# A change to a kernel

A Trainium2 kernel in raw Bass. Each change is traced through the code before it is run; then its result is given, and at the end why.

## The inputs

From the reference program:

~~~python
D_MODEL = 1024
BATCH = 1
SEQ = 512
DEPTH = 2
N_A_LAYERS = DEPTH // 2
N_B_LAYERS = DEPTH - N_A_LAYERS
EPS = 1e-6
A_HEADS = 8
A_DK = 128
A_DV = 256
A_QK_W = A_HEADS * A_DK
A_V_W = A_HEADS * A_DV
A_CONV_CH = 2 * A_QK_W + A_V_W
A_IN_W = A_CONV_CH + A_V_W + 2 * A_HEADS
CONV_W = 4
CHUNK = 64
B_Q_HEADS = 32
B_KV_HEADS = 4
B_GROUP = B_Q_HEADS // B_KV_HEADS
B_HD = 64
B_W = B_Q_HEADS * B_HD
B_KV_W = B_KV_HEADS * B_HD
WINDOW = 128
BLOCK = 128
N_BUCKETS = 32
MAX_DIST = 128
N_MIXERS = 2
POOL_WINDOWS = (2, 4, 8, 16)
N_POOL_GROUPS = len(POOL_WINDOWS)
POOL_GROUP_DIM = D_MODEL // N_POOL_GROUPS
CONV_KERNEL = 31
D_FF = ((8 * D_MODEL // 3 + 255) // 256) * 256
RMS_EPS = 1e-6
LN_EPS = 1e-5
FFN_RESIDUAL_WEIGHT = 0.5
N_POOL_LAYERS = len(range(0, DEPTH, N_MIXERS))
N_CONV_LAYERS = len(range(1, DEPTH, N_MIXERS))
_drawn_inputs = setup_inputs
def setup_inputs(seed=0):
    out = dict(first_inputs(seed))
    for name, value in second_inputs(seed + 1).items():
        if name != "x":
            out[name + "_2"] = value
    return out
def setup_inputs(seed=0):
    import zlib
    import numpy as np
    out = dict(_drawn_inputs(seed))
    spreads = {}
    factors = {'a_norm': 2.756,
     'a_o_gain': 4.891,
     'kv_norm': 8.0,
     'k_gain': 8.0,
     'b_norm': 8.0,
     'b_q_gain': 8.0,
     'b_sinks': 64.0,
     'pool_b_2': 200.0,
     'conv_b_pw1_2': 200.0,
     'conv_b_dw_2': 200.0,
     'conv_ln_b_2': 200.0,
     'conv_b_pw2_2': 200.0,
     'norm_g_2': 8.0,
     'ffn_w_in_2': 4.272,
     'ffn_w_out_2': 4.262,
     'pool_w_2': 2.956,
     'pool_scale_2': 32.184,
     'conv_w_pw1_2': 35.339,
     'conv_w_dw_2': 35.662,
     'conv_ln_g_2': 64.0,
     'conv_w_pw2_2': 26.998}
    for name, (base, spread) in spreads.items():
        noise = np.random.default_rng([zlib.crc32(name.encode()), seed]).standard_normal(out[name].shape)
        drawn = base * np.exp(spread * noise) if base else spread * noise
        out[name] = __import__('jax').numpy.asarray(drawn.astype(out[name].dtype))
    for name, factor in factors.items():
        out[name] = (out[name] * factor).astype(out[name].dtype)
    return out
~~~

## The kernel

This version passes the check below. Parts that the changes do not touch are left out, as marked.

~~~python
import math
from contextlib import ExitStack
import numpy as np
import concourse.bass as bass
from concourse import mybir
F32 = mybir.dt.float32
F32R = mybir.dt.float32r
ACT = mybir.ActivationFunctionType
ALU = mybir.AluOpType
P = 128
D = 1024
T = 512
# ... lines 13 to 47 left out
TILES = A_TILES + "II" + B_TILES
T_KV = len(A_TILES)
T_B = T_KV + 2
T_FF = [len(TILES)]
# ... lines 52 to 54 left out
T_FF.append(len(TILES))
TILES += FF_TILES
T_FF.append(len(TILES))
# ... lines 58 to 62 left out
T_FF.append(len(TILES))
TILES += FF_TILES
CHUNKS = {"I": 2, "O": 8, "F": 8, "P": 8}
def weight_slots():
    slots, last = [], 1
    for t in range(len(TILES)):
        first = next((x for x in T_FF if x <= t < x + len(FF_ORDER)), None)
# ... lines 70 to 79 left out
        last = slots[-1]
# ... lines 81 to 84 left out
CHUNK_CREDIT, SPLIT_CREDIT, IN_CREDIT, OUT_CREDIT = 1, 2, 4, 8
def chunks_before(t):
    return sum(CHUNKS[k] for k in TILES[:t])
def in_before(t):
    return 2 * TILES[:t].count("I") + 8 * TILES[:t].count("F")
# ... lines 90 to 108 left out
    def wait(self, eng, name, i=0):
        eng.wait_ge(self.sem, i * self.n + (self.n + self.pos[name] + 1))
    def before(self, eng, name, i=0):
# ... lines 112 to 135 left out
def build(nc, x, a_norm, a_w_in, a_conv, a_A_log, a_dt_bias, a_o_gain, a_w_out, kv_norm, w_kv,
# ... lines 137 to 140 left out
    with ctx:
# ... lines 142 to 279 left out
        in_free = sem("in_free")
# ... lines 281 to 323 left out
        def round_tile(act, t, i=None, period=0):
            act.wait_ge(raw_loaded[t % 2], at(lambda u: 16 * (u // 2 + 1), t, i, period))
            if t >= 2 or i is not None:
                act.wait_ge(chunk_done, at(lambda u: chunks_before(u - 1) + CHUNK_CREDIT, t, i, period))
            nc.scalar.activation(w_hi[:, weight_slot(t)], w_raw[:, t % 2], ACT.Copy).then_inc(hi_done, 1)
        def split_tile(dve, t, i=None, period=0):
            dve.wait_ge(hi_done, at(lambda u: u + 1, t, i, period))
            nc.vector.tensor_tensor(w_lo[:, weight_slot(t)], w_raw[:, t % 2], w_hi[:, weight_slot(t)].bitcast(F32),
                                    ALU.subtract).then_inc(lo_done, 1)
        def arriving(pe, h_from, wh, wl, banks, read=None, behind={}):
            for k in range(KC):
                pe.wait_ge(h_ready, h_from + k + 1)
                for c in range(2):
# ... lines 337 to 342 left out
                    elif c == 1 and read is not None:
# ... lines 344 to 353 left out
        def pe_tile(pe, t, i=None, period=0, h_from=None, all_free=False, between=None, read=None, behind={}):
# ... lines 355 to 357 left out
            if kind == "I":
                bank = 2 * ((in_before(t) // 2) % 2)
                pe.wait_ge(in_free, at(in_before, t, i, period) + (IN_CREDIT if all_free else IN_CREDIT - 2))
# ... lines 361 to 398 left out
        def in_all_free(eng, t, i=None, period=0):
            eng.wait_ge(in_free, at(in_before, t, i, period) + IN_CREDIT)
# ... lines 401 to 491 left out
        def act_h(act, q, after={}):
# ... lines 493 to 497 left out
        def act_gained(act, m, q, t, gain, last=None, before_last=None):
            for n in range(KC):
# ... lines 500 to 503 left out
                if n == KC - 1 and last is not None and m != POOL_STAT:
                    round_tile(act, last)
# ... lines 506 to 660 left out
            gates_dve.done("be", v.tensor_tensor(g["beta_exp"][:], g["beta_exp"][:], g["beta"][:], ALU.mult))
# ... lines 662 to 665 left out
        def pe_filler(pe, tiles, i=None, period=0, h_from=None):
            def parts():
                for u in tiles:
                    pe.wait_ge(lo_done, at(lambda w: w + 1 + SPLIT_CREDIT, u, i, period))
                    wh, wl = w_hi[:, weight_slot(u)], w_lo[:, weight_slot(u)]
                    if h_from is not None and u == tiles[0]:
                        pe.wait_ge(in_free, in_before(u) + IN_CREDIT - 2)
# ... lines 673 to 676 left out
                    if TILES[u] == "F":
                        pe.wait_ge(pair_ready, pairs_before(u) + 1)
                        buf = pairs_before(u) % 2
                        for n in range(8):
                            pe.wait_ge(in_free, in_before(u) + (n - 1 + IN_CREDIT))
# ... lines 682 to 690 left out
                    for c in range(2):
                        pe.wait_ge(in_free, at(in_before, u, i, period) + (c - 1 + IN_CREDIT))
# ... lines 693 to 850 left out
        def act_take_q(act, c, i):
# ... lines 852 to 858 left out
            elif not isinstance(i, int):
                n_dve.before(act, f"cv{c + 6}{TAPS - 1}", i)
            nc.scalar.activation(conv_in[:, c % 2, TAPS - 1:], ps[:, c % 2], ACT.Copy).then_inc(in_free, 1)
# ... lines 862 to 864 left out
        def act_a_first(act):
            n_act.begin(act, n_act.n)
            round_tile(act, 1)
            for c in (0, 1):
                act_take_q(act, c, -1)
            round_tile(act, 2)
# ... lines 871 to 873 left out
            round_tile(act, 3)
# ... lines 875 to 879 left out
            round_tile(act, 4)
# ... lines 881 to 884 left out
        def act_a(act, i):
            fn = nc.scalar.activation
            last, held = last_pair(i), held_pair(i)
            def take_z(c):
                t, r, period = a_tile_at(c // 2, i)
                wait_chunk(act, t, c % 2, r, period)
                fn(z_gate[:, c], ps[:, c % 2], ACT.Silu).then_inc(in_free, 1)
# ... lines 892 to 894 left out
            def rounded(k):
                if last:
                    k = {1: None, 2: 2, 3: 3, 4: None, 5: 4, 6: 5, 7: None}[k]
                    if k is not None:
                        round_tile(act, T_KV - 6 + k)
                elif held and k >= 6:
                    if k == 6:
                        round_tile(act, *a_tile_at(0, i + 1))
                else:
                    round_tile(act, *a_tile_at(k, i))
# ... lines 905 to 955 left out
            for c in range(TC):
# ... lines 957 to 963 left out
                elif c == 2:
# ... lines 965 to 997 left out
            if last:
                round_tile(act, T_KV)
            else:
                round_tile(act, *a_tile_at(1 if held else 0, i + 1))
# ... lines 1002 to 1007 left out
        def dve_tap(dve, c, j, i, n=None):
            v = nc.vector
            if j == 0:
# ... lines 1011 to 1014 left out
                dve.wait_ge(in_free, at(in_before, t, r, period) + (2 + IN_CREDIT))
# ... lines 1016 to 1028 left out
        def dve_a_first(dve):
# ... lines 1030 to 1033 left out
            split_tile(dve, 1)
            dve.wait_ge(conv_pad, 1)
            convolved(0)
            split_tile(dve, 2)
            dve_gates(dve)
            convolved(2)
            split_tile(dve, 3)
# ... lines 1041 to 1043 left out
            split_tile(dve, 4)
            convolved(6)
        def dve_a(dve, i):
# ... lines 1047 to 1052 left out
            def split(k):
                if last:
                    k = {1: None, 2: 2, 3: 3, 4: None, 5: 4, 6: 5, 7: None}[k]
                    if k is not None:
                        split_tile(dve, T_KV - 6 + k)
                elif held and k >= 6:
                    if k == 6:
                        split_tile(dve, *a_tile_at(0, i + 1))
                else:
                    split_tile(dve, *a_tile_at(k, i))
            def held_adds(n):
                if last and n >= 0:
                    t = T_KV - 4 + n // 8
                    wait_chunk(dve, t, n % 8)
                    dve.wait_ge(in_free, in_before(t) + n % 8 + IN_CREDIT)
                    v.tensor_tensor(xT[:, n % 8], xT[:, n % 8], ps[:, n % 2], ALU.add).then_inc(in_free, 1)
# ... lines 1069 to 1111 left out
            for l in lv:
# ... lines 1113 to 1116 left out
                elif l == 2:
# ... lines 1118 to 1125 left out
                elif l == 2 and not last:
# ... lines 1127 to 1166 left out
            for a in heads:
                t, r, period = a_tile_at(a, i)
                for d in range(2):
                    dve.wait_ge(in_free, at(in_before, t, r, period) + (d + 1 + IN_CREDIT))
# ... lines 1171 to 1193 left out
            if held:
                split_tile(dve, *a_tile_at(1, i + 1))
# ... lines 1196 to 1202 left out
            if last:
                add_chunks(dve, t, range(4, 8), r, period)
                split_tile(dve, T_KV)
# ... lines 1206 to 1216 left out
            split_tile(dve, 4 + NA, i, NA)
            add_chunks(dve, t + 1, range(4, 8), r, period)
        NB = 2 * len("IIO")
# ... lines 1220 to 1285 left out
        def act_kv(act):
            fn = nc.scalar.activation
            round_tile(act, T_B)
            for c in range(2):
                act.wait_ge(in_free, in_before(T_KV) + c + 1 + IN_CREDIT)
# ... lines 1291 to 1295 left out
            round_tile(act, T_B + 1)
# ... lines 1297 to 1302 left out
            round_tile(act, T_B + 2)
# ... lines 1304 to 1315 left out
        def dve_kv(dve):
# ... lines 1317 to 1321 left out
            split_tile(dve, T_KV + 1)
            dve_widen(dve, 1)
            dve_copied(dve, 1)
            def taken(c):
                wait_chunk(dve, T_KV + c // 2, c % 2)
                v.tensor_tensor(kvf[:, c], ps[:, c], n_rstd[:], ALU.mult).then_inc(in_free, 1)
            taken(0)
            taken(1)
            split_tile(dve, T_B)
# ... lines 1331 to 1338 left out
            split_tile(dve, T_B + 1)
# ... lines 1340 to 1353 left out
            split_tile(dve, T_B + 2)
# ... lines 1355 to 1360 left out
        def b_out_tile(j, pp):
            return (T_B + 4 + 3 * pp, j) if pp == 0 or not last_step(j, pp) else (T_FF[0] - 1, None)
        def last_step(j, pp):
            return isinstance(j, int) and 2 * j + pp == B_STEPS - 1
        def held_step(j, pp):
            return isinstance(j, int) and 2 * j + pp == B_STEPS - 2
        T_HELD = T_FF[0] - 2
        def pe_q_squares(pe, j, pp, bank=2):
# ... lines 1369 to 1373 left out
        def pe_b(pe, j, pp):
# ... lines 1375 to 1377 left out
            fill = pe_filler(pe, (T_HELD,)) if last else pe_filler(pe, (T_B + 2 + 3 * pp, T_B + 3 + 3 * pp), j, NB)
# ... lines 1379 to 1393 left out
            def turn(b):
# ... lines 1395 to 1399 left out
                else:
                    if last:
                        out_all_free(pe, T_FF[0] - 1)
                    elif pp == 0:
                        out_all_free(pe, T_B + 2, j, NB)
                    else:
                        out_all_free(pe, T_B + 2 + 3, j, NB)
# ... lines 1407 to 1417 left out
                        lo = B_HD * odd
                        ins = mm(ps[lo:lo + B_HD, 6 + b // 2, (b % 2) * 256:(b % 2) * 256 + 256], v_cur[:, b - half],
                                 probs_T[:, b % 2, half, odd::2, :], start=half == 0, stop=half == n - 1)
                m(f"pv{b}", ins)
            scores(0)
            fill(2 if last else 4)
            scores(1)
            fill(4)
            turn(0)
            scores(2)
            fill(3 if last else 4)
            values(0)
            turn(1)
            scores(3)
            fill(4)
            values(1)
            turn(2)
            fill(3)
            values(2)
            if last:
                in_all_free(pe, T_FF[0])
                pe_warm(2, 0)
            fill(2)
            turn(3)
            if not last:
                pe_q_squares(pe, j, pp)
            fill(3)
            if last:
                pe_warm(1, 0)
            values(3)
            if last:
                pe_warm(2, 0)
            else:
                fill(8)
                fill(0)
            t, i = b_out_tile(j, pp)
            if not held_step(j, pp):
                pe_tile(pe, t, i, NB)
        def act_q_take(act, c, t, i, j, pp):
            wait_chunk(act, t, c, i, NB)
            q_act.done(f"sq{c}{pp}", nc.scalar.activation(q_sq[:, c], ps[:, c], ACT.Square))
            nc.scalar.activation(q_cur[:, 1 - pp, c], ps[:, c], ACT.Copy).then_inc(in_free, 1)
        def act_z_take(act, c, t, i, pp):
            wait_chunk(act, t, c, i, NB)
            nc.scalar.activation(zb_gate[:, 1 - pp, c], ps[:, c], ACT.Silu).then_inc(in_free, 1)
        def act_q_hi(act, j, pp):
            b_pe.wait(act, f"S3{pp}", j)
            for c in range(2):
                q_act.wait(act, f"sq{c}{pp}", j)
                q_act.done(f"hi{c}{pp}", nc.scalar.activation(q_hi[:, pp, c], q_sq[:, c], ACT.Copy))
        def act_q_root(act, j, pp, bank=2, meanwhile=None):
            for c in range(2):
                q_pe.wait(act, f"ss{c}{pp}", j)
                q_act.done(f"ln{c}{pp}", nc.scalar.activation(q_sq[:, c], ps[:, bank + c], ACT.Ln, bias=eps[:, 0:1], scale=1.0 / B_HD))
            if meanwhile is not None:
                meanwhile()
            for c in range(2):
                q_act.wait(act, f"ln{c}{pp}", j)
                q_act.done(f"rq{c}{pp}", nc.scalar.activation(q_sq[:, c], q_sq[:, c], ACT.Exp, scale=-0.5))
        def act_group(act, j):
            if not isinstance(j, int) or j:
                b_pe.wait(act, "pv31", j - 1)
            b_act.done("kc1", nc.scalar.activation(
                k_cur[:], k_rev[:, bass.ds(j, 1), :].rearrange("p o t -> p (o t)"), ACT.Copy))
            b_act.done("vc1", nc.scalar.activation(
                v_cur[:], v_rev[:, :, bass.ds(j, 1), :].rearrange("p q o d -> p q (o d)"), ACT.Copy))
        def act_b(act, j, pp):
            fn = nc.scalar.activation
            t = T_B + 2 + 3 * pp
            last = last_step(j, pp)
            m = lambda name, ins: b_act.done(f"{name}{pp}", ins)
            def exps(b):
                b_dve.wait(act, f"neg{b}{pp}", j)
                for hh in range(4):
                    p = probs[:, b % 2, hh, 0:width(b)]
                    ins = fn(p, p, ACT.Exp, bias=small["neg"][:, b % 2, hh:hh + 1], accum_out=small["sum"][:, b % 2, hh:hh + 1])
                m(f"ex{b}", ins)
                b_dve.wait(act, f"sd{b}{pp}", j)
                m(f"se{b}", fn(small["sinke"][:, b % 2], small["sinkd"][:, b % 2], ACT.Exp))
            def copy(b):
# ... lines 1498 to 1504 stand in the diff
            exps(2)
            if not last:
                act_q_take(act, 0, t, j, j, pp)
            copy(1)
            exps(3)
            if not last:
                act_q_take(act, 1, t, j, j, pp)
                act_q_hi(act, j, pp)
            copy(2)
            if last:
                round_tile(act, T_FF[0])
            else:
                round_tile(act, t + 2, j, NB)
            copy(3)
            def operand():
                for c in range(2):
                    b_dve.wait(act, f"gt{c}{pp}", j)
                    fn(a_hi[:, pp, c], zb_gate[:, pp, c], ACT.Copy).then_inc(a_hi_ready, 1)
            if last:
                operand()
            else:
                act_q_root(act, j, pp, meanwhile=operand)
                act_z_take(act, 0, t + 1, j, pp)
# ... lines 1528 to 1534 stand in the diff
                q_dve.done(f"lo{c}{pp}", nc.vector.tensor_tensor(q_lo[:, c], q_sq[:, c], q_hi[:, pp, c].bitcast(F32), ALU.subtract))
        def dve_q_scale(dve, j, pp):
            for c in range(2):
                q_act.wait(dve, f"rq{c}{pp}", j)
                q = q_cur[:, 1 - pp, c]
                q_dve.done(f"nq{c}{pp}", nc.vector.scalar_tensor_tensor(q, q, col("q_gain", 0), q_sq[:, c],
                                                                        ALU.mult, ALU.mult))
        def dve_b(dve, j, pp):
            v = nc.vector
            t = T_B + 2 + 3 * pp
            last = last_step(j, pp)
            m = lambda name, ins: b_dve.done(f"{name}{pp}", ins)
            own = lambda name: b_dve.wait(dve, f"{name}{pp}", j)
            sink = sinks[:, bass.ds(j * 8 + 4 * pp, 4)]
            def tops(b):
                b_pe.wait(dve, f"S{b}{pp}", j)
                if b == 0:
                    dve.wait_ge(bias_loaded[pp], j * 16 + 16)
                w, r = width(b), {k: x[:, b % 2] for k, x in small.items()}
                m(f"sk{b}", v.tensor_scalar(r["sink"], sink, 1.0, None, ALU.mult))
                for hh in range(4):
                    o = (hh // 2) * 256
                    ins = v.tensor_tensor_reduce(
                        out=probs[:, b % 2, hh, 0:w], in0=ps[:, 2 + hh % 2, o:o + w],
                        in1=bias_cur[:, pp, hh, 0:w], scale=1.0, scalar=-3.0e38, op0=ALU.add, op1=ALU.max,
                        accum_out=r["max"][:, hh:hh + 1])
                m(f"add{b}", ins)
                own(f"add{b}")
                m(f"top{b}", v.tensor_tensor(r["top"], r["max"], r["sink"], ALU.max))
                own(f"top{b}")
                m(f"neg{b}", v.tensor_scalar(r["neg"], r["top"], -1.0, None, ALU.mult))
                m(f"sd{b}", v.tensor_tensor(r["sinkd"], r["sink"], r["top"], ALU.subtract))
            def norms(b):
                w, r = width(b), {k: x[:, b % 2] for k, x in small.items()}
                b_act.wait(dve, f"se{b}{pp}", j)
                m(f"dn{b}", v.tensor_tensor(r["den"], r["sum"], r["sinke"], ALU.add))
                own(f"dn{b}")
                m(f"ri{b}", v.reciprocal(r["inv"], r["den"]))
                own(f"ri{b}")
                p = probs[:, b % 2, :, 0:w]
                m(f"pn{b}", v.tensor_tensor(p, p, r["inv"].rearrange("p (h o) -> p h o", o=1).to_broadcast([P, 4, w]),
                                            ALU.mult))
            def copy(b):
                b_pe.wait(dve, f"pt{b}{pp}", j)
                m(f"pd{b}", v.tensor_copy(probs_T[:, b % 2, 1].rearrange("p h q -> p (h q)"), ps[:, 5]))
            def held_adds(*ns):
                for n in ns if last else ():
                    wait_chunk(dve, T_HELD, n)
                    v.tensor_tensor(xT[:, n], xT[:, n], ps[:, n % 2], ALU.add).then_inc(in_free, 1)
            tops(0)
            held_adds(0)
# ... lines 1586 to 1592 stand in the diff
            norms(1)
            held_adds(3)
            copy(1)
            tops(3)
            held_adds(4)
            norms(2)
            held_adds(5)
            copy(2)
            norms(3)
            held_adds(6, 7)
            if last:
                split_tile(dve, T_FF[0])
            else:
                dve_q_lo(dve, j, pp)
            copy(3)
            if not last:
                split_tile(dve, t + 2, j, NB)
            b_pe.wait(dve, f"pv3{pp}", j)
            for c in range(2):
                o = ps[:, 6:8].rearrange("p k (b c q) -> p c k b q", b=2, c=2)[:, c]
                z = zb_gate[:, pp, c].rearrange("p (k b q) -> p k b q", k=2, b=2)
                m(f"gt{c}", v.tensor_tensor(z, z, o, ALU.mult))
            t_out, i = b_out_tile(j, pp)
            dve_pair(dve, t_out, zb_gate[:, pp], i, NB)
            if not last:
# ... lines 1618 to 1626 stand in the diff
        f_silu, f_gated = sem("f_silu"), sem("f_gated")
        band_stored, band_loaded = sem("band_stored"), sem("band_loaded")
        MIX = (1, 5, 6, 2, 3, 7, 4)
        MIX_EARLY, MIX_LATE = (1, 2, 5), (6, 3, 7, 4)
        HS_ORDER = MIX_EARLY + MIX_LATE
        RING = 10
        MIX_TILES = 2 * (FF_STEPS - PLAIN)
        PER_FF = 7 * MIX_TILES
        mix_sum = {x: sem(f"mix_sum{x}") for x in (5, 6, 7, 3)}
        mix_hi, mix_lo, mix_done = sem("mix_hi"), sem("mix_lo"), sem("mix_done")
        mix_copied, mix_joined = sem("mix_copied"), sem("mix_joined")
        mix_silu, mix_hidden = sem("mix_silu"), sem("mix_hidden")
        pair_half = sem("pair_half")
        hs_made, hs_summed, hs_hi, hs_lo = sem("hs_made"), sem("hs_summed"), sem("hs_hi"), sem("hs_lo")
        SNAPS, JOINS, SILUS, HIDDENS = ("p1", "p5", "u2"), ("c11", "c12", "c22"), ("s0", "s22", "s21"), ("h0", "h22", "h21")
        def step_tile(f, s, u):
            return T_FF[f] + FF_ORDER.index((u, s))
        def mixed_at(s, u):
            return 2 * (s - PLAIN) + "gu".index(u)
        def mixed_before(f, s, u):
            return f * MIX_TILES + mixed_at(s, u)
        def quarters_before(f, s, u, x):
            return f * PER_FF + 7 * mixed_at(s, u) + MIX.index(x)
        def pe_order():
            order = []
            for s in range(PLAIN, FF_STEPS):
                for u in "gu":
                    order += [(s, u, 1), (s, u, 5)]
                    if u == "u":
                        order.append((s, "g", 4))
                    elif s % 2 == 0 and s > PLAIN:
                        order.append((s - 1, "u", 4))
                    order += [(s, u, x) for x in (6, 2, 3, 7)]
                    if u == "u" and s % 2 == 0:
                        order.append((s, u, 4))
            return order
        PE_ORDER = pe_order()
        assert len(PE_ORDER) == PER_FF
        def multiplied(eng, f, s, u, x):
            eng.wait_ge(mix_done, f * PER_FF + PE_ORDER.index((s, u, x)) + 1)
        def pair_chunks(f, r):
            return chunks_before(end_of(f)) - 8 * (FF_PAIRS - 1 - r)
        def pair_outs(f, r):
            return out_before(end_of(f)) - 8 * (FF_PAIRS - 1 - r)
        def corner(t, r, c):
            raw = w_raw[:, t % 2].rearrange("p (j k i n) -> p j i k n", j=2, i=2, n=P)
            return raw[:, c, r]
        def mix_weight(t, x):
            return {1: lambda: corner(t, 0, 0), 2: lambda: corner(t, 0, 1), 5: lambda: mix_s1, 6: lambda: mix_s2,
                    7: lambda: corner(t, 1, 0), 3: lambda: corner(t, 0, 1), 4: lambda: corner(t, 1, 1)}[x]()
        def mix_slot(f, s, u, x):
            k = (quarters_before(0, s, u, x)) % RING
            both = wg[:, k] if k < 7 else wu[:, k - 7]
            return [both[:, h].rearrange("p (k n) -> p k n", n=P) for h in range(2)]
        def mix_input(x):
            return mix_early[:, MIX_EARLY.index(x)] if x in MIX_EARLY else mix_late[:, MIX_LATE.index(x)]
        def bank_of(u, x):
            b = {1: 0 if u == "g" else 2, 5: 3, 2: 1}[{6: 1, 7: 1, 4: 1, 3: 5}.get(x, x)]
            return ps[:, b, 0:HT]
        def pe_mix(pe, f, s, u, *xs):
            for x in xs:
                i = mixed_before(f, s, u)
                pe.wait_ge(mix_lo, quarters_before(f, s, u, x) + 1)
                if s == PLAIN:
                    pe.wait_ge(hs_lo, 7 * f + HS_ORDER.index(x) + 1)
                if x == 1:
                    if s == PLAIN and u == "g":
                        in_all_free(pe, step_tile(f, s, u))
                    elif s > PLAIN and u == "g":
                        pe.wait_ge(mix_silu, 3 * (i // 2 - 1) + 3)
                    elif s > PLAIN:
                        pe.wait_ge(mix_hidden, 3 * (i // 2 - 1) + 3)
                elif x == 5 and mixed_at(s, u):
                    pe.wait_ge(mix_joined, 3 * (i - 1) + 2)
                elif x == 2 and mixed_at(s, u):
                    pe.wait_ge(mix_joined, 3 * (i - 1) + 1)
                elif x == 6:
                    pe.wait_ge(mix_copied, 3 * i + 1)
                elif x == 3:
                    pe.wait_ge(mix_copied, 3 * i + 2)
                elif x == 7:
                    pe.wait_ge(mix_copied, 3 * i + 3)
                elif x == 4:
# ... lines 1710 to 1717 left out
        def pe_half(pe, f, r, h, *ns):
# ... lines 1719 to 1723 left out
            for n in ns:
# ... lines 1725 to 1727 left out
                elif h == 0:
# ... lines 1729 to 1736 left out
                elif n == 7:
# ... lines 1738 to 1744 left out
        def pe_ff(pe, f, m, q):
            t = T_FF[f]
# ... lines 1747 to 1779 left out
        def ff_silu(act, f, s, c):
            act.wait_ge(in_free, in_before(step_tile(f, s, "g")) + (c + 1 + IN_CREDIT))
# ... lines 1782 to 1784 left out
        def high_half(act, f, s, d):
            if s < PLAIN:
                act.wait_ge(in_free, in_before(step_tile(f, s, "u")) + (d + 1 + IN_CREDIT))
            else:
# ... lines 1789 to 1791 left out
                elif d == 0 and s % 2:
                    act.wait_ge(pair_half, FF_PAIRS * f + (s - 1) // 2)
                elif d == 0:
# ... lines 1795 to 1805 left out
        def quarter_high(act, f, s, u, *xs):
# ... lines 1807 to 1809 left out
            for x in xs:
# ... lines 1811 to 1817 left out
                elif j >= 4:
# ... lines 1819 to 1821 left out
        def copy(act, f, s, u, name):
# ... lines 1823 to 1827 left out
            elif s > PLAIN:
# ... lines 1829 to 1843 left out
        def round_out(act, f, s):
# ... lines 1845 to 1850 left out
            elif s % 2:
# ... lines 1852 to 1896 left out
        def act_ff(act, f, m):
            t = T_FF[f]
# ... lines 1899 to 1901 left out
            round_tile(act, t + 2)
# ... lines 1903 to 1905 left out
            round_tile(act, t + 3)
# ... lines 1907 to 1909 left out
            round_tile(act, t + 4)
# ... lines 1911 to 1940 left out
        def round_after(act, f):
            act.wait_ge(pair_half, FF_PAIRS * (f + 1))
            round_tile(act, end_of(f) + 1)
# ... lines 1944 to 1951 left out
        def hs_sum(dve, f, x):
# ... lines 1953 to 1956 left out
            elif x == 5:
                dve.wait_ge(hs_summed, 4 * f + 1)
                out, a, b = hs_a[:, :, right], hs_a[:, :, right], hs_a[:, :, left]
            elif x == 6:
# ... lines 1961 to 1971 left out
        def ff_scale(dve, f, s, c):
            t = step_tile(f, s, "g")
            wait_chunk(dve, t, c)
            nc.vector.tensor_tensor(f_gate[:, c], ps[:, c], n_rstd[:], ALU.mult).then_inc(in_free, 1)
# ... lines 1976 to 1978 left out
        def ff_product(dve, f, s, c):
# ... lines 1980 to 1983 left out
            nc.vector.tensor_tensor(f_hid[:, c], f_gate[:, c], ps[:, 2 + c], ALU.mult).then_inc(in_free, 1)
# ... lines 1985 to 2006 left out
        def quarter_sum(dve, f, s, u, *xs):
# ... lines 2008 to 2010 left out
            for x in xs:
# ... lines 2012 to 2015 left out
                elif x == 6:
# ... lines 2017 to 2021 left out
                elif x == 7:
# ... lines 2023 to 2043 left out
        def hidden(dve, f, s, name):
# ... lines 2045 to 2049 left out
            elif name == "h22":
# ... lines 2051 to 2131 left out
        def dve_ff(dve, f, m, gain, ending):
            t = T_FF[f]
            split_tile(dve, t + 1)
            dve_widen(dve, m)
            split_tile(dve, t + 2)
# ... lines 2137 to 2147 left out
            split_tile(dve, t + 3)
# ... lines 2149 to 2154 left out
            split_tile(dve, t + 4)
# ... lines 2156 to 2222 left out
            dve.sem_inc(in_free, 2 * MIX_TILES)
            ending(end_of(f))
        def dve_ff_next(dve, q, gain):
            def ending(end):
                def add(n):
                    if n == 5:
                        split_tile(dve, end + 1)
# ... lines 2230 to 2321 left out
        def act_pool(act, q):
            act_root(act, POOL_STAT, bank=4)
            for g in range(4):
                act_pool_out(act, g)
                if g == 2:
                    round_tile(act, T_POOL + 1)
        def dve_pool(dve, q, gain):
# ... lines 2329 to 2336 left out
            def add(n):
# ... lines 2338 to 2341 left out
                if n == 1:
                    split_tile(dve, T_POOL + 1)
# ... lines 2344 to 2372 left out
        def pe_conv(pe, m, q):
# ... lines 2374 to 2376 left out
            with pe.Fori(0, KC // 2 - 1) as i:
                t = T_PW1 + NC
                pe_tile(pe, t, i, NC, between=lambda: pe.wait_ge(in_free, at(in_before, t, i, NC) + IN_CREDIT))
# ... lines 2380 to 2383 left out
            for n in range(KC):
# ... lines 2385 to 2388 left out
                elif n == KC - 2:
# ... lines 2390 to 2451 left out
        def act_glu(act, base, i=None):
            t = T_PW1 + base
            if i is not None:
                round_tile(act, t + 1, i, NC)
            round_tile(act, t + 2, i, NC)
# ... lines 2457 to 2461 left out
        def act_conv(act, m):
# ... lines 2463 to 2466 left out
            for n in range(KC):
# ... lines 2468 to 2470 left out
                elif n < 2:
# ... lines 2472 to 2488 left out
            round_tile(act, T_PW2 + 1)
# ... lines 2490 to 2494 left out
            for s in (2, 3):
# ... lines 2496 to 2498 left out
                round_tile(act, T_PW2 + s)
            round_tile(act, T_PW2 + 4)
        def dve_glu(dve, base, i=None):
            v, t = nc.vector, T_PW1 + base
            for c in range(2):
# ... lines 2504 to 2510 left out
                v.tensor_tensor(own, ps[:, c:c + 1, :], rstd, ALU.mult).then_inc(in_free, 2)
                dve.wait_ge(glu_act, n + 1 if i is None else i * 2 + (n + 1))
                dve.wait_ge(in_free, at(in_before, t, i, NC) + (2 * c + 2 + IN_CREDIT))
# ... lines 2514 to 2531 left out
        def dve_conv(dve, m):
# ... lines 2533 to 2536 left out
            split_tile(dve, T_PW1 + 1)
            dve_widen(dve, m - 1)
            split_tile(dve, T_PW1 + 2)
# ... lines 2540 to 2542 left out
            for i in range(KC // 2):
                t = T_PW1 + NC + 2 * i
                if i < KC // 2 - 1:
                    split_tile(dve, t + 1)
# ... lines 2547 to 2553 left out
                if i < KC // 2 - 1:
                    split_tile(dve, t + 2)
# ... lines 2556 to 2575 left out
            split_tile(dve, T_PW2 + 1)
# ... lines 2577 to 2582 left out
            for s in range(3):
                add_chunks(dve, T_PW2 + s, range(4 if s == 0 else 2, 8))
                if s < 2:
                    add_chunks(dve, T_PW2 + s + 1, range(0, 2))
                    dve_pair(dve, T_PW2 + s + 2, dw_y[:, 2 * s + 4:2 * s + 6])
                    split_tile(dve, T_PW2 + s + 2)
            split_tile(dve, T_FF[3])
# ... lines 2590 to 2756 left out
        def pe_first_tile(pe):
            wh, wl = w_hi[:, weight_slot(0)], w_lo[:, weight_slot(0)]
            pe.wait_ge(cols_ready, 1)
            for k in range(KC):
# ... lines 2761 to 2763 left out
                elif k == KC // 2:
# ... lines 2765 to 2772 left out
        def act_setup(act):
            act.sem_inc(in_free, IN_CREDIT)
# ... lines 2775 to 2870 left out
        def act_last(act, m, t):
            nc.scalar.activation(table_junk[:], eps[:, 0:1], ACT.Sqrt).then_inc(junk_ready, 1)
            for n in range(KC):
# ... lines 2874 to 2876 left out
                elif n == 1:
# ... lines 2878 to 2921 left out
        T_A_END, T_B_END = T_KV, T_FF[0]
        def added(t):
            return lambda e, n: out_added(e, t, n)
        def end_of(f):
            return T_FF[f] + 2 + 3 * (FF_STEPS - 1)
# ... lines 2927 to 2930 left out
        def _(sp):
# ... lines 2932 to 2953 left out
            def b_step(j, pp):
                t = T_B + 2 + 3 * pp
                for k, c in enumerate((0, B_W)):
                    load(sp, t + k, cols256(b_w_in[0], bass.ds(j * 512 + (256 * (pp + 1) + c), 256)), j, NB)
                load(sp, t + 2, rows256(b_w_out[0], bass.ds(j * 512 + 256 * pp, 256)), j, NB)
# ... lines 2959 to 2962 left out
            load(sp, T_FF[0] - 1, rows256(b_w_out[0], slice(B_W - 256, B_W)))
            def ff(f):
                t, (l, k) = T_FF[f], FF_W[f]
# ... lines 2966 to 3027 left out
        def _(act):
# ... lines 3029 to 3037 left out
            round_tile(act, T_KV + 1)
# ... lines 3039 to 3046 left out
            act_gained(act, 2, 3, T_B_END - 1, gain_of("norm_g", 0), last=T_FF[0] + 1)
# ... lines 3048 to 3050 left out
            act_gained(act, 4, 5, T_POOL, gain_of("norm_g", 2 * KC), last=T_FF[1] + 1)
            act_ff(act, 1, 4)
            act_gained(act, 5, 6, end_of(1), gain_of("norm_g", 3 * KC), last=T_FF[2] + 1, before_last=lambda: round_after(act, 1))
# ... lines 3054 to 3058 left out
            act_gained(act, 8, 8, T_PW2 + 3, gain_of("norm_g", 5 * KC), last=T_FF[3] + 1)
# ... lines 3060 to 3134 left out
~~~

## The check

Each version is built for the chip and then run in the instruction-level simulator with its race detector on. The run must end, and the outputs must be finite and agree with the reference within bounds. A version can fail by a data race, a semaphore race, a deadlock, NaN or inf, wrong values, a read of memory that it has not written, or a refusal by the build. The simulator fills memory that was never written with NaN and refuses most reads of bytes that still belong to an earlier tile.

## Change 1, to the kernel above

~~~diff
--- before.py
+++ after.py
@@ -1498,7 +1498,9 @@
                 b_pe.wait(act, f"pt{b}{pp}", j)
                 m(f"pc{b}", fn(probs_T[:, b % 2, 0].rearrange("p h q -> p (h q)"), ps[:, 4], ACT.Copy))
             exps(0)
-            if not last:
+            if last:
+                round_tile(act, T_FF[0] - 1)
+            else:
                 round_tile(act, t + 1, j, NB)
             exps(1)
             copy(0)
@@ -1528,7 +1530,8 @@
                 if pp == 1:
                     act_group(act, j + 1)
                 act_z_take(act, 1, t + 1, j, pp)
-                round_tile(act, t + 3, j, NB)
+                if not held_step(j, pp):
+                    round_tile(act, t + 3, j, NB)
         def dve_q_lo(dve, j, pp):
             for c in range(2):
                 q_act.wait(dve, f"hi{c}{pp}", j)
@@ -1586,7 +1589,9 @@
             norms(0)
             tops(1)
             held_adds(1)
-            if not last:
+            if last:
+                split_tile(dve, T_FF[0] - 1)
+            else:
                 split_tile(dve, t + 1, j, NB)
             tops(2)
             held_adds(2)
@@ -1618,9 +1623,7 @@
                 dve_q_scale(dve, j, pp)
             if last:
                 dve_gained(dve, 3, gain_of("norm_g", 0), lambda n: add_chunks(dve, t_out, (n,), i, NB))
-            elif held_step(j, pp):
-                split_tile(dve, t + 3, j, NB)
-            else:
+            elif not held_step(j, pp):
                 add_chunks(dve, t_out, range(0, 2), i, NB)
                 split_tile(dve, t + 3, j, NB)
                 add_chunks(dve, t_out, range(2, 8), i, NB)
~~~

### Trace

1. Hunks in order.
 - Hunk 1 (`act_b`, after `exps(0)`): the last step gains `round_tile(act, T_FF[0] - 1)`. It touches `w_raw`, `w_hi`, `raw_loaded`, `chunk_done`, `hi_done`.
 - Hunk 2 (end of `act_b`): the held step loses `round_tile(act, t + 3, j, NB)`.
 - Hunk 3 (`dve_b`, after `held_adds(1)`): the last step gains `split_tile(dve, T_FF[0] - 1)`. It touches `hi_done`, `w_lo`, `lo_done`.
 - Hunk 4 (end of `dve_b`): the held step loses `split_tile(dve, t + 3, j, NB)`. Other non-last steps keep theirs.

2. Tile numbers. NB = 6 and there are 8 steps (4 KV heads, two `pp` each). The held step is 6 (j=3, pp=0) and the last is 7 (j=3, pp=1). In step 6, t + 18 = T_B+20, so the q tile is T_B+20, the z tile T_B+21, the out tile T_B+22 = `T_HELD`, and `t + 3` is T_B+23 = `T_FF[0] - 1`. The removed calls and the added ones therefore handle the same tile, once each. Rounding order stays T_B+22, T_B+23, T_B+24, so the `hi_done` and `lo_done` counts keep meeting `u + 1`. `last_step` and `held_step` both need an int `j`; the ACT call sites are not printed, but `act_b` reaches `last` at j=3 only with an int.

3. Hunk 1: can the round block? It waits `raw_loaded` for T_B+23 and `chunks_before(T_FF[0] - 2) + 1`, that is, all chunks through T_B+21. PE finishes those in step 6 by `fill(8)` and `fill(0)`. The load of T_B+23 sits in SP order after step loads whose tiles were split by step 6. Nothing from step 7 is needed, so this closes.

4. Hunk 3: is there a cycle? DVE's split waits for ACT's round, which follows `exps(0)`, which waits `neg0` and `sd0` from `tops(0)`. DVE has issued `tops(0)` already, and `norms(0)` even waits `se0` earlier. PE needs T_B+23 only in the final `pe_tile`. `round_tile(act, T_FF[0])` comes later on ACT, and its split follows `norms(3)` on DVE. No cycle is found.

5. Slots. `w_hi[:, weight_slot(T_FF[0] - 1)]` is now written later than before under the same chunk wait. PE reads it through `b_out_tile`, which names the same `T_FF[0] - 1`. The raw buffer is `(T_FF[0] - 1) % 2`, and T_B+23 and T_B+5 have one parity. Operands are the same kinds as elsewhere, SBUF to SBUF. Closed.

6. Hunks 2 and 4 also remove a wait. In step 6 ACT ended with `act_z_take(act, 1, t + 1, j, pp)` and then the round. DVE ended with a split that waited `hi_done` for that round. The Trainium skill states that ScalarE's queue is strict FIFO, so this wait placed DVE after the z take. What did that order protect?

7. First candidate: `zb_gate[:, 1]`, written by `act_z_take` in step 6 and read by DVE's `gt` in step 7. DVE now passes `split_tile(dve, T_FF[0] - 1)`, whose round follows both z takes on ACT, well before `gt`. That order is restored in time.

8. Second candidate: `in_free`. Its incrementers around this point are ACT, by `nc.scalar.activation(zb_gate[:, 1 - pp, c], ps[:, c], ACT.Silu).then_inc(in_free, 1)`, and DVE, by `held_adds`: `v.tensor_tensor(xT[:, n], xT[:, n], ps[:, n % 2], ALU.add).then_inc(in_free, 1)`. `held_adds` in `dve_b` waits only `wait_chunk(dve, T_HELD, n)`. Its counterpart in `dve_a` also has `dve.wait_ge(in_free, in_before(t) + n % 8 + IN_CREDIT)`; the one in `dve_b` has no such line.

9. Numbers. Let N = `in_before(T_HELD)`, with credit 4. After z take 0, `in_free` is N-1+4; after z take 1 it is N+4. `pe_filler` in its "F" branch waits `in_before(u) + (n - 1 + IN_CREDIT)` for chunk n. `T_HELD` being of kind "F" is consistent with the eight `in_free` increments in `held_adds` and with `in_all_free(pe, T_FF[0])` after sixteen fill parts; the string itself is left out.
 - Chunk 0 (bank 0) needs N-1+4, so z take 0 is enough.
 - Chunk 1 (bank 1) needs N+4, intended to mean that z take 1 has left bank 1.
 - Chunk 2 needs N+1+4, intended to mean add 0 is done.

10. Can `held_adds(0)` now come before z take 1? DVE leaves step 6 after `dve_q_scale`, which waits `rq` from `act_q_root`. ACT issues that before z take 0. Step 7's `tops(0)` waits `S0` and `bias_loaded`. The visible needs of scores (scaled `q_cur`, `k_cur`) are met before z take 1. Then chunk 0 of `T_HELD` waits N-1+4, `pair_ready` and `lo_done`, none of which needs z take 1: the pair uses `operand()`, which precedes the z takes. So `held_adds(0)` may increment `in_free` with z take 1 outstanding.

11. Then `in_free` reads N-1+4+1 = N+4, and PE's wait for chunk 1 passes on DVE's increment in place of ACT's. PE may write bank 1 while ACT still reads `ps[:, 1]`. The Trainium skill says a TensorE write and a ScalarE access on one bank and quadrant collide. Either increment can satisfy the wait, so the semaphore itself no longer identifies its producer.

12. Does another printed line reorder them? `norms(0)` waits `se0`, which ACT issues after z take 1, but it stands after `held_adds(0)`. The new split also stands after `held_adds(0)` and `held_adds(1)`. `turn(0)` on PE comes after `fill(4)`, hence after chunk 1. The bodies of `scores` are left out; a wait there on something ACT does after z take 1 would close the gap, but ACT's next act is `exps(0)`, which itself needs `S0`, so scores(0) cannot wait on that. In scores(0) only a direct `in_free` wait could, and none is printed there.

13. Contrast: other places that hand `in_free` from one engine to another carry an explicit wait first, for example `act.wait_ge(in_free, in_before(T_KV) + c + 1 + IN_CREDIT)` in `act_kv` and the waits in `ff_silu` and `high_half`. Before the change, the held split was the handover at this point.

14. Weighing. Deadlock, slot and operand questions closed. The remaining fault is that z take 1 (ACT) and `held_adds(0)` (DVE) increment `in_free` unordered while PE waits for N+4. Actual bank 1 overlap needs a slow ACT and so is only possible; the unordered increments exist on every schedule. The forecast is a semaphore race on `in_free`, with the PSUM bank 1 race as its consequence.

Verdict before the run: it fails with a semaphore race (chance of passing: 14 in 100).

### Result

The version failed with a semaphore race.

~~~text
SemaphoreRace: DVE (I-7335) increments semaphore 105:in_free from 104 to 105 and is not ordered after PE (I-16690)'s wait for it >= 104, which can be met by Activation (I-2228) (incremented it to 104) and also by this update: on hardware the wait may pass after either.
~~~

## Trying a fix

Steps 8 to 11 found this: PE's wait for `in_free` at 104 is chunk 1's N+4, Activation's increment is z take 1, and DVE's increment to 105 is `held_adds(0)`. The adds in `dve_b` need the `in_free` wait that those in `dve_a` already have.

~~~diff
--- before.py
+++ after.py
@@ -1584,4 +1584,5 @@
                 for n in ns if last else ():
                     wait_chunk(dve, T_HELD, n)
+                    dve.wait_ge(in_free, in_before(T_HELD) + n + IN_CREDIT)
                     v.tensor_tensor(xT[:, n], xT[:, n], ps[:, n % 2], ALU.add).then_inc(in_free, 1)
             tops(0)
~~~

For n = 0 DVE waits for N+4, so its increment follows z take 1 and every increment that PE's wait counted. Later adds wait for counts which DVE's own earlier adds supply. Z take 1 needs only step 6 chunks, so no cycle appears. The number of increments is unchanged. The remaining risk is another order, among left-out lines, that the removed held split supplied. Chance of passing: 86 in 100.

The patched version passed the check.

The run confirms that the wait cures the race and that the rest of the change holds with it in the simulator; the patched version was not run on a chip. Add 0 now comes only after z take 1, as it did before the change. For n of 1 or more the wait asks for the previous add of DVE itself, which this fault did not need, so those waits are not proven necessary. The printed lines show no other place to mend.

## Why change 1 failed

An increment that a wait did not count is safe when it is ordered after the wait, or after the increments that the wait counted. The message reports that the first order is missing, and nothing supplied the second. Before the change, the held step's `split_tile(dve, t + 3, j, NB)` supplied the second order: it waited on `hi_done` from a round that ACT issued after both z takes.

A chip could be harmed (not run): if ACT lags, PE may write bank 1 while z take 1 reads it, and the PSUM page says that such a collision raises an error and corrupts reads.

The trace in hindsight. The forecast was right, by the right cause. Steps 8 to 11 decided it.

Step 13 overreads two of its examples. The printed waits in `ff_silu` and `high_half` follow increments that DVE itself makes in `ff_scale` and `ff_product`, and no printed line there has ACT increment `in_free` next, so they show ACT waiting for DVE's work and not a handover of the count. The third example, in `act_kv`, likewise follows DVE's increments in `taken`, and any increment that ACT makes after it is in left-out lines. The forecast does not rest on them.

Step 9 rested on the left-out tile string for kind "F", and steps 10 and 12 on the left-out body of `scores`; the message settles that no wait there closes the gap. The second fault named, the bank 1 overlap, follows from the same missing order; the patched version's wait removes it too.

To carry over. When a split or round is moved, list what its wait ordered besides its own tile. If another engine takes over incrementing a counting semaphore just after it, check that some order still puts its increments after the previous engine's last one, or after the waits that they could otherwise meet.
